# A change to a kernel

A Trainium2 kernel in raw Bass. Each change is traced through the code before it is run; then its result is given, and at the end why.

## The inputs

From the reference program:

~~~python
D_MODEL = 1024
BATCH = 1
SEQ = 512
DEPTH = 2
GRID_W = 64
CTX_LEN = 256
N_EVEN = (DEPTH + 1) // 2
N_ODD = DEPTH // 2
RNN_WIDTH = D_MODEL // 2
LRU_HEADS = 8
LRU_HEAD_DIM = RNN_WIDTH // LRU_HEADS
LRU_CONV = 4
LRU_C = 8.0
LRU_A_MIN = 0.9
LRU_A_MAX = 0.999
HYENA_WIDTH = D_MODEL // 2
HYENA_ORDER = 2
HYENA_SHORT_CONV = 3
FILTER_EMB = 33
FILTER_HIDDEN = 64
HYENA_DECAY_TARGET = 1e-2
HYENA_FAST_PCT = 0.3
HYENA_SLOW_PCT = 1.5
HYENA_SHIFT = 0.05
IN_WIDTH = 2 * RNN_WIDTH + (HYENA_ORDER + 1) * HYENA_WIDTH
CONF_KERNEL = 31
N_EXPERTS = 16
EC_CAPACITY = 2
EXPERT_FF = 1024
N_MOD = 6
EPS = 1e-6
DEPTH_2 = 1
N_MIXERS = 4
MIX_WIDTH = 256
HEAD_DIM = 64
N_HEADS = 4
NORM_EPS = 1e-6
NEG_INF = -1e30
GDN_CONV = 4
GDN_CHUNK = 64
SG_CHUNK = 128
SG_GROUPS = 4
SG_GROUP_DIM = MIX_WIDTH // SG_GROUPS
RWKV_DECAY_RANK = 64
RWKV_A_RANK = 64
RWKV_GN_EPS = 64e-5
RW_WIDTH = 3 * MIX_WIDTH + RWKV_DECAY_RANK + RWKV_A_RANK
NSA_KV_DIM = HEAD_DIM
NSA_CMP_LEN = 32
NSA_SEL_BLOCK = 64
def setup_inputs(seed=0):
    out = dict(first_inputs(seed))
    for name, value in second_inputs(seed + 1).items():
        if name != "x":
            out[name + "_2"] = value
    return out
def setup_inputs(seed=0):
    import zlib
    import numpy as np
    out = dict(_drawn_inputs(seed))
    spreads = {}
    factors = {'conv_a_b': 2.772,
     'lru_br': 51.932,
     'lru_bi': 27.395,
     'conv_b_b': 6.671,
     'filt_freq': 2.904,
     'cf_b1': 8.0,
     'cf_dw_b': 7.293,
     'cf_ln_b': 8.0,
     'cf_b2': 8.0,
     'sg_ln_gain_2': 4.685,
     'sg_ln_bias_2': 32.819,
     'sg_b_s_2': 3.004,
     'rw_w_up_2': 3.293,
     'rw_a0_2': 5.545,
     'rw_k_k_2': 136.26,
     'rw_k_a_2': 3.283,
     'rw_gn_bias_2': 8.0,
     'nsa_cmp_pos_2': 4.99,
     'gdn_norm_2': 2.736,
     'rw_gn_gain_2': 2.978}
    for name, (base, spread) in spreads.items():
        noise = np.random.default_rng([zlib.crc32(name.encode()), seed]).standard_normal(out[name].shape)
        drawn = base * np.exp(spread * noise) if base else spread * noise
        out[name] = jnp.asarray(drawn.astype(out[name].dtype))
    for name, factor in factors.items():
        out[name] = (out[name] * factor).astype(out[name].dtype)
    return out
~~~

## The kernel

This version passes the check below. Parts that the changes do not touch are left out, as marked.

~~~python
import itertools
import math
import numpy as np
import concourse.bass as bass
from concourse import mybir
F32 = mybir.dt.float32
ALU = mybir.AluOpType
ACT = mybir.ActivationFunctionType
AXX = mybir.AxisListType.X
P = 128
T = 512
D = 1024
KD = D // P
NT = T // P
TC = 256
NE = 16
NPAIR = NE // 2
# ... lines 18 to 38 left out
HALVES = [slice(0, 64), slice(64, 128)]
QKV, GZ, SU, SV, SZ, RK, RZ, NQ, NKV, NZ, NPROJ = 0, 6, 8, 10, 12, 14, 21, 23, 25, 28, 30
# ... lines 41 to 149 left out
        at = -(-nc.sbuf_base // 32) * 32
# ... lines 151 to 163 left out
        self.bank = [nc.alloc_psum_tensor(f"bank{i}", [P, 512], F32) for i in range(8)]
# ... lines 165 to 171 left out
    def up(self, sem, name=None, step=1):
# ... lines 173 to 178 left out
    def at(self, name):
        sem, value = self.known[name] if self.known else ("vector", 1)
        return self.sem(sem), value
    def vec(self, ins, name=None):
        ins.then_inc(*self.up("vector", name))
        self.nc.vector.wait_ge(self.sems["vector"], self.count["vector"])
    def act(self, ins, name=None):
        ins.then_inc(*self.up("scalar", name))
        self.nc.scalar.wait_ge(self.sems["scalar"], self.count["scalar"])
    def pool(self, ins, name):
        ins.then_inc(*self.up("pool", name))
    def mm(self, out, lhsT, rhs, start=True, stop=True):
        return self.nc.tensor.matmul(out, lhsT, rhs, start=start, stop=stop, skip_group_check=True)
# ... lines 192 to 245 left out
        ins = k.mm(k.bank[b][32 * g:32 * g + 32, 0:P], k.con("ones", 0, 32), src[:, g * P:(g + 1) * P], c == 0, c == kd - 1)
# ... lines 247 to 374 left out
def pair_scalar(k, f, name, i):
    k.nc.scalar.wait_ge(*k.at(f"{name}.a{i}"))
    k.act(k.nc.scalar.copy(f.u[:, 1 + i % 2, :], k.bank[f.banks[i % 2][0]][:, LOW]), f"{name}.p{i}")
# ... lines 378 to 494 left out
        ins = k.turn(k.bank[4 + g % 2][:, j * P:(j + 1) * P], rows[:, j * P:(j + 1) * P])
# ... lines 496 to 525 left out
        self.both = at.sb("filt_both", [P, RW])
# ... lines 527 to 535 left out
class Mixer:
    def __init__(self, k):
        at = Place(k.nc, k.base)
# ... lines 539 to 547 left out
        more = lru.then()
# ... lines 549 to 552 left out
        self.xz = [self.pr[:, 0:KR, :].rearrange("p c (q t) -> p c q t", q=2), more.sb("z_halves", [P, KR, 2, T // 2])]
# ... lines 554 to 624 left out
    t, bank = k.nc.tensor, k.bank
# ... lines 626 to 642 left out
    t, bank = k.nc.tensor, k.bank
# ... lines 644 to 671 left out
    v, bank, SPL = k.nc.vector, k.bank, k.SPL
# ... lines 673 to 721 left out
    v, bank, q, parts = k.nc.vector, k.bank, f.q, f.parts
# ... lines 723 to 784 left out
def kept_scalar(k, m, o, j):
    s, ps = k.nc.scalar, k.bank[j % 4]
    s.wait_ge(*k.at(f"sp.bins{o}.{j}"))
    if j == 0:
        k.act(s.copy(m.kf[:, o, 8, :], ps[:, :]))
    parts = P if j < 8 else 1
    k.act(s.copy(m.kf[0:parts, o, j, :], ps[0:parts, :]), f"sp.kept{o}.{j}")
# ... lines 792 to 803 left out
        ins = k.mm(k.bank[b][:, :], k.W[:, n % 2, c, :], k.H[:, c, :], c == 0, c == KD - 1)
# ... lines 805 to 811 left out
        ins = k.mm(k.bank[6][:, 0:TC], k.W[:, n % 2, c, :], m.xc[:, c, :], c == 0, c == KD - 1)
# ... lines 813 to 818 left out
def other_sync(k, m, u):
# ... lines 820 to 824 left out
    for i, (r, o) in enumerate(zip(HALVES, OTHERS)):
        p.dma_start(m.other[r, u % 2, 0:n], x[o, :]).then_inc(*k.up(f"other{u % 2}{i}", f"lu{u}.other{i}", 16))
def unit_tensor(k, m, u):
    t, bank = k.nc.tensor, k.bank
# ... lines 829 to 834 left out
    for d in range(2):
        w = 2 * (d * KR + c)
        for i, (r, o) in enumerate(zip(HALVES, OTHERS)):
# ... lines 838 to 841 left out
    s, bank = k.nc.scalar, k.bank
# ... lines 843 to 881 left out
    t, bank = k.nc.tensor, k.bank
# ... lines 883 to 893 left out
def hyena_turn_scalar(k, m, o):
    k.nc.scalar.wait_ge(*k.at(f"hy{o}.turned"))
    k.nc.scalar.wait_ge(*k.at("lu7.done"))
    for q in range(4):
        k.act(k.nc.scalar.copy(m.zt[:, q, :], k.bank[q][:, :]), f"hy{o}.time{q}")
def hyena_bins_tensor(k, m, o):
    t, bank = k.nc.tensor, k.bank
# ... lines 901 to 911 left out
    v, bank, kf, sd = k.nc.vector, k.bank, m.kf, m.sd
# ... lines 913 to 925 left out
    t, bank = k.nc.tensor, k.bank
# ... lines 927 to 968 left out
        ins = k.mm(k.bank[4 + i % 4][:, :], out_weights(k, m, i % 3)[:, c, :], m.pr[:, 4 + c, :], c == 0, c == KD - 1)
# ... lines 970 to 1000 left out
def mixer0_sync(k, m, experts):
# ... lines 1002 to 1019 left out
    p.dma_start(k.C[:, NFIRST:], a["consts"][:, NFIRST:NKEPT]).then_inc(*k.up("consts_more", "consts.more", 16))
# ... lines 1021 to 1030 left out
def mixer0_tensor(k, m, experts):
# ... lines 1032 to 1051 left out
            unit_tensor(k, m, UNIT_AFTER[n])
        if n in ROWS_BEHIND:
            next(rows)
    for o in range(2):
        hyena_turn_tensor(k, m, o)
        next(rows, None)
        block_tensor(k, 16 + 2 * o, 6, f"in{14 + 2 * o}.out")
        next(rows, None)
        hyena_bins_tensor(k, m, o)
        next(rows, None)
        block_tensor(k, 17 + 2 * o, 7, f"in{15 + 2 * o}.out")
        next(rows, None)
        hyena_back_tensor(k, m, o)
        next(rows, None)
    out_tensor(k, m, experts)
    t.wait_ge(*k.at("consts.more"))
    fence(k, "layer0", "tensor")
def mixer0_vector(k, m, experts):
    v = k.nc.vector
    opening_vector(k, m, m.filters)
    rows_vector(k, 1, k.mrow)
    rows = adaln_vector(k, 2 * KD, NEARLY)
    for n in range(KR):
        v.wait_ge(*k.at(f"cc{n}.mm"))
        dwconv_vector(k, m.ra[:, n, :], k.bank[6][:, 0:TC], TC, "conv_a_w", n, KR, 4, 1, "conv_a_b", n,
                      f"cc.conv{n}")
        v.wait_ge(*k.at(f"in{n}.mm"))
        dwconv_vector(k, m.pr[:, KR + n, :], k.bank[7][:, :], T, "conv_a_w", n, KR, 4, 1, "conv_a_b", n, f"cx.conv{n}")
        if n >= 2:
            for d in range(2):
                unit_vector(k, m, n - 2, d)
        if n == 0:
            mods_vector(k, 1)
    chains = {4: [(2, 0), (2, 1)], 5: [(3, 0), (3, 1)]} | {6 + 2 * i + d: [(4 + i, d)] for i in range(KR) for d in range(2)}
    for n in range(KR, 16):
        v.wait_ge(*k.at(f"in{n}.mm"))
        c = n - KR
        dwconv_vector(k, m.pr[:, 8 + c, :], k.bank[6 + n % 2][:, :], T, "conv_b_w", c, 12, 3, 1, "conv_b_b", c, f"in{n}.out")
        if c < KR:
            folded_vector(k, m, 0, c)
        for u, d in chains.get(n, ()):
            unit_vector(k, m, u, d)
        if n in ROWS_BEHIND:
            next(rows)
    next(rows)
    next(rows)
    hyena_products_vector(k, m, 0)
    next(rows)
    next(rows)
    for c in range(KR):
        hyena_out_vector(k, m, 0, c)
        folded_vector(k, m, 1, c)
    hyena_products_vector(k, m, 1)
    all_steps(rows)
    for c in range(KR):
        gated_vector(k, m, c)
    for c in range(KR):
        hyena_out_vector(k, m, 1, c)
    out_vector(k, m, experts)
    v.wait_ge(*k.at("consts.more"))
    fence(k, "layer0", "vector")
def gated_vector(k, m, c):
    k.nc.vector.wait_ge(*k.at(f"in{16 + c}.out"))
    k.vec(k.nc.vector.tensor_tensor(m.pr[:, KR + c, :], m.pr[:, KR + c, :], m.pr[:, c, :], ALU.mult), f"ya{c}")
def mixer0_scalar(k, m):
    s = k.nc.scalar
    opening_scalar(k, m, m.filters)
    for j in range(9):
        kept_scalar(k, m, 1, j)
    s.wait_ge(*k.at("rate"))
    for u in range(2 * KR):
        unit_scalar(k, m, u)
    for o in range(2):
        hyena_turn_scalar(k, m, o)
        for c in (2 * o, 2 * o + 1):
            s.wait_ge(*k.at(f"in{16 + c}.mm"))
            k.act(s.activation(m.pr[:, c, :], k.bank[6 + c % 2][:, :], ACT.Gelu_apprx_tanh), f"in{16 + c}.out")
    root_table_scalar(k)
    for c in range(KD):
        square_scalar(k, "e0.n", c, k.H[:, c, :], k.X[:, c, :], f"wo.out{c}")
# ... lines 1132 to 1137 stand in the diff
        self.layer, self.name = layer, f"e{layer}"
        low = at.sb("experts" + L, [P, NRING - 3 - layer, 4, FF])
        ring = [low[:, n, :, :] for n in range(NRING - 3 - layer)]
        self.ht = at.sb("h_tm" + L, [P, NT, D])
        if layer:
            ring.insert(4, at.sb("experts_high" + L, [P, 4, FF])[:, :, :])
        self.told = at.sb("probs" + L, [P, NT, NE + 1])
        self.pb = self.told[:, :, 0:NE]
        self.sl = at.sb("slots" + L, [P, NT, NE])
        work = k.W[:, 0, :, :].rearrange("p k c -> p (k c)")
        self.left = work[0:3 * NE, 0:T].rearrange("p (s t) -> p s t", s=2)
        self.best = work[0:3 * NE, 512:512 + CAP]
        self.late, self.both = work[0:NE, 576:576 + CAP], work[0:NE, 640:640 + CAP]
        self.bar, self.over = work[0:NE, 704:705], work[0:NE, 705:706]
        self.bars = work[0:NE, 768:768 + P]
        self.overs = work[0:NE, 896:896 + P]
        self.mark = work[:, 0:2 * NT * NE].rearrange("p (n q e) -> p n q e", n=NT, q=2)
        self.pm = at.sb("pick" + L, [P, NT, 2, CAP])
        self.pt, self.tok = k.R, k.mrow
        self.place = k.nc.alloc_sbuf_tensor_at("place" + L, [P, 1], mybir.dt.uint32, offset=at.next)
        at.next += 32
        self.gate = at.sb("gate" + L, [P, 2, 2])
        self.yy = at.sb("y" + L, [P, D])
        self.pm0 = self.yy[:, 0:512].rearrange("p (n e c) -> p n e c", n=NT, e=2)
        top = Place(k.nc, (k.nc.sbuf_usable_end - 2336) // 32 * 32 if layer else k.spare - 2336)
        self.rt = top.sb("router" + L, [P, KD, NE])
        self.sh = top.sb("router_shift" + L, [P, NE])
        self.raw = top.sb("raw" + L, [P, P + NE])
        self.rs = top.sb("roots" + L, [P, NT])
        self.rg = (Place(k.nc, k.cond) if layer else top).sb("router_gain" + L, [P, KD + 1, 32])
        late = Place(k.nc, k.spare)
        assert at.next <= late.next
        spare = late.sb("spare" + L, [P, 4, FF])
        self.hst = late.sb("hs_t" + L, [P, 2, 4, P])
        assert layer == 0 or late.next <= k.nc.sbuf_usable_end
        self.xs = k.W[:, 1, :, :]
        self.ring = [spare[:, :, :]] + ring
        self.ring += [k.H[:, :, :].rearrange("p (k c) t -> p k (c t)", k=4), k.slot[:, :, :]]
# ... lines 1176 to 1182 stand in the diff
        i, q, e, j = self.order[n]
        return f"{self.name}.down{i}.{e}.{j}" if q == 2 else f"{self.name}.up{i}.{e}.{j}.{q}"
def router_sync(k, m):
    k.nc.sync.dma_start(m.rt[:, :, :], k.a["router"][m.layer].rearrange("p (k e) -> p k e", k=KD)).then_inc(
        *k.up("router", f"{m.name}.router", 16))
def unit_sync(k, m, n, h=None):
    i, q, e, j = m.order[n]
    dst = m.ring[n % NRING]
    if q == 2:
        src = k.a["exp_w2"][m.layer].rearrange("i f j p (k c) -> i f j p k c", k=4)[i, e, j]
    else:
        src = k.a[f"exp_w{q}"][m.layer].rearrange("e j p (k f) -> e j p k f", k=4)[2 * i + e, j]
    if h is None:
        k.nc.sync.dma_start(dst, src).then_inc(*k.up(f"ring{n % NRING}", f"{m.name}.w{n}", 16))
    else:
        c = slice(2 * h, 2 * h + 2)
        k.nc.sync.dma_start(dst[:, c, :], src[:, c, :]).then_inc(*k.up(f"half{h}{n % 2}", f"{m.name}.w{n}.{h}", 16))
def experts_sync(k, m, early):
    p, last = k.nc.sync, len(m.order)
    for n in range(last - 2):
        if n in early:
            continue
        if n in m.halved:
            for h in range(2):
                p.wait_ge(*k.at(f"{m.name}.begun" if h == 0 else m.used(n - NRING)))
                unit_sync(k, m, n, h)
            continue
        if n == NRING - 1:
            p.wait_ge(*k.at(f"{m.name}.pick0"))
        elif n >= NRING:
            p.wait_ge(*k.at(m.used(n - NRING)))
        unit_sync(k, m, n)
    for h in range(2):
        for n in (last - 2, last - 1):
            if h == 0:
                p.wait_ge(*k.at(m.used(n - NRING)))
            unit_sync(k, m, n, h)
def landed(k, m, n, halves=range(2)):
    if n in m.halved:
        for h in halves:
            k.nc.tensor.wait_ge(*k.at(f"{m.name}.w{n}.{h}"))
    else:
        k.nc.tensor.wait_ge(*k.at(f"{m.name}.w{n}"))
def router_vector(k, m):
    v = k.nc.vector
    gain_vector(k, 2, "norm2_g", 8 * m.layer, m.layer, 32)
    k.vec(v.memset(m.rg[:, :, :], 0.0))
    k.vec(v.memset(m.rg[:, KD, NE:32], 1.0))
    v.wait_ge(*k.at(f"{m.name}.router"))
    shift = k.MOD[:, m.layer, 24:24 + KD, 0].unsqueeze(2).broadcast_to([P, KD, NE])
    k.vec(v.tensor_tensor(m.rg[:, 0:KD, 0:NE], m.rt[:, :, :], shift, ALU.mult))
    k.vec(v.tensor_reduce(m.sh[:, :], m.rg[:, 0:KD, 0:NE].rearrange("p k e -> p e k"), AXX, ALU.add))
    k.vec(v.tensor_tensor(m.rg[:, 0:KD, 0:NE], m.rt[:, :, :], k.GA[:, 2, :].unsqueeze(2).broadcast_to([P, KD, NE]), ALU.mult),
          f"{m.name}.gains")
def route_sums_tensor(k, m, c, squares):
    t, b = k.nc.tensor, k.bank[2]
    t.wait_ge(*k.at(f"{m.name}.n.sq{c}"))
    if c == 0:
        t.wait_ge(*k.at(f"{m.name}.gains"))
    for left, src in ((m.rg[:, c, :], k.X[:, c, :]), (m.rg[:, KD, :], squares)):
        for g in range(4):
            ins = k.mm(b[32 * g:32 * g + 32, 0:P], left, src[:, g * P:(g + 1) * P], c == 0 and src is not squares,
                       c == KD - 1 and src is squares)
    if c == 0:
        ins = k.mm(b[:, P:P + NE], k.con("ones"), m.sh[:, :], False, True)
    ins.then_inc(*k.up("tensor", f"{m.name}.n.sum{c}"))
def route_tensor(k, m):
    t, bank, name = k.nc.tensor, k.bank, m.name
    t.wait_ge(*k.at(f"{name}.raw"))
    k.turn(bank[1][:, 0:P], m.raw[:, 0:P]).then_inc(*k.up("tensor", f"{name}.columns"))
    tokens_tensor(k, m, 0)
    tokens_tensor(k, m, 1)
    t.wait_ge(*k.at(f"{name}.softmax"))
    flat = m.sl.rearrange("p n e -> p (n e)")
    for n in range(NT // 2):
        ins = k.turn(bank[2][0:3 * NE, n * P:(n + 1) * P], flat[:, n * NE:(n + 3) * NE])
    ins.then_inc(*k.up("tensor", f"{name}.probs"))
    for n in range(2, NT):
        tokens_tensor(k, m, n)
    constants_tensor(k, 0, NSEARCH)
# ... lines 1263 to 1282 left out
    s, bank, name = k.nc.scalar, k.bank, m.name
# ... lines 1284 to 1295 left out
    v, bank, name, SM = k.nc.vector, k.bank, m.name, k.SM
# ... lines 1297 to 1346 left out
def places_tensor(k, m, i):
    t, b = k.nc.tensor, k.bank[7 if i else 5]
    t.wait_ge(*k.at(f"{m.name}.told" if i < 2 else f"{m.name}.pick{i}"))
    for n in range(NT):
        ins = k.mm(b[:, 0:NE + 1], picked(m, i)[:, n, :, :].rearrange("p e c -> p (e c)"), m.told[:, n, :], n == 0, n == NT - 1)
    ins.then_inc(*k.up("tensor", f"{m.name}.found{i}"))
def places_vector(k, m, i):
# ... lines 1354 to 1358 left out
    for e, r in enumerate(HALVES):
# ... lines 1360 to 1363 left out
def fetched(i):
    return i >= NPAIR - NFETCH
def rows_of(m, i):
    return m.ht[:, i - (NPAIR - NFETCH), :]
def rows_pool(k, m):
# ... lines 1369 to 1371 left out
    for i in range(NPAIR - NFETCH, NPAIR):
        g.wait_ge(*k.at(f"{m.name}.place{i}"))
        if i == NPAIR - NFETCH:
# ... lines 1375 to 1379 left out
def gather_tensor(k, m, i, h):
    t, b = k.nc.tensor, k.bank[6 + h]
    t.wait_ge(*k.at(f"{m.name}.gate{i}" if i else f"{m.name}.pick0"))
    if i == h == 0:
        for c in range(4):
            if c == 3:
                t.wait_ge(*k.at(f"{m.name}.xs0.0.0"))
            for n in range(NT):
                ins = k.mm(first_bank(k, c)[:, c * P:(c + 1) * P], m.ht[:, n, c * P:(c + 1) * P], picked(m, 0)[:, n, :, :],
                           n == 0, n == NT - 1)
            ins.then_inc(*k.up("tensor", f"{m.name}.first{c}"))
        return
    if fetched(i):
        t.wait_ge(*k.at(f"{m.name}.xr{i}"))
    for c in range(4 * h, 4 * h + 4):
        dst = b[:, (c % 4) * P:(c % 4 + 1) * P]
        if fetched(i):
            ins = k.turn(dst, rows_of(m, i)[:, c * P:(c + 1) * P])
        else:
            for n in range(NT):
                ins = k.mm(dst, m.ht[:, n, c * P:(c + 1) * P], picked(m, i)[:, n, :, :], n == 0, n == NT - 1)
    ins.then_inc(*k.up("tensor", f"{m.name}.gather{i}.{h}"))
def gather_scalar(k, m, i, h):
    first = i == h == 0
    if not first:
        k.nc.scalar.wait_ge(*k.at(f"{m.name}.gather{i}.{h}"))
    for c in range(4 * h, 4 * h + 4):
        if first:
            k.nc.scalar.wait_ge(*k.at(f"{m.name}.first{c}"))
        b = first_bank(k, c) if first else k.bank[6 + h]
        k.act(k.nc.scalar.activation(m.xs[:, c, :], b[:, (c % 4) * P:(c % 4 + 1) * P], ACT.Identity,
                                     bias=k.MOD[:, m.layer, 24 + c, 0:1], scale=k.GA[:, 2, c:c + 1]),
              f"{m.name}.xs0.0.{c}" if first else f"{m.name}.xs{i}.{h}" if c % 4 == 3 else None)
def up_tensor(k, m, i, e, between=None):
    t = k.nc.tensor
    for j in range(2):
        if e == 0 and i + j:
            t.wait_ge(*k.at(f"{m.name}.xs{i}.{j}"))
        for q, w in ((0, 1), (1, 3)):
            n = m.unit[i, w, e, j]
            landed(k, m, n)
            for c in range(4):
                if i == e == j == q == 0:
                    t.wait_ge(*k.at(f"{m.name}.xs0.0.{c}"))
                for f in range(2):
                    ins = k.mm(k.bank[2 - 2 * e + q][HALVES[f], :], m.xs[:, 4 * j + c, 64 * e:64 * e + 64],
                               m.ring[n % NRING][:, c, 512 * f:512 * f + 512], j + c == 0, j == 1 and c == 3)
                if n == 0 and c == 1:
                    ins.then_inc(*k.up("tensor", f"{m.name}.begun"))
            ins.then_inc(*k.up("tensor", m.used(n)))
            if between and j == q == 0:
                between()
def up_scalar(k, m, i, e):
    k.nc.scalar.wait_ge(*k.at(m.used(m.unit[i, 3, e, 1])))
    k.act(k.nc.scalar.activation(m.hs[:, e, :], k.bank[2 - 2 * e][:, :], ACT.Silu), f"{m.name}.silu{i}.{e}")
def up_vector(k, m, i, e):
    v = k.nc.vector
    v.wait_ge(*k.at(f"{m.name}.silu{i}.{e}"))
    k.vec(v.tensor_tensor(m.hs[:, e, :], m.hs[:, e, :], k.bank[3 - 2 * e][:, :], ALU.mult), f"{m.name}.hs{i}.{e}")
def hidden_tensor(k, m, i, e):
    t, bank = k.nc.tensor, k.bank
    t.wait_ge(*k.at(f"{m.name}.hs{i}.{e}"))
    for c in range(4):
        ins = k.turn(bank[2 + e][:, c * P:(c + 1) * P], m.hs[:, e, c * P:(c + 1) * P])
    ins.then_inc(*k.up("tensor", f"{m.name}.hidden{i}.{e}"))
def hidden_scalar(k, m, i, e):
    k.nc.scalar.wait_ge(*k.at(f"{m.name}.hidden{i}.{e}"))
    k.act(k.nc.scalar.copy(m.hst[:, e, :, :], fm3(k.bank[2 + e][:, :], 4)), f"{m.name}.hst{i}.{e}")
def scatter_bank(k, i, c):
    return k.bank[4 + c % (4 if i == NPAIR - 1 else 2)]
def scatter_tensor(k, m, i, chunks=range(KD)):
    t, back = k.nc.tensor, 4 if i == NPAIR - 1 else 2
    t.wait_ge(*k.at(f"{m.name}.pt{i}"))
    for c in chunks:
        t.wait_ge(*k.at(f"{m.name}.yy{i}.{c}"))
        if c >= back:
            t.wait_ge(*k.at(f"{m.name}.add{i}.{c - back}"))
        k.mm(scatter_bank(k, i, c)[:, :], m.yy[:, c * P:(c + 1) * P], m.pt[:, :]).then_inc(
            *k.up("tensor", f"{m.name}.scatter{i}.{c}"))
def scatter_vector(k, m, i, chunks=range(KD)):
    v = k.nc.vector
    for c in chunks:
        v.wait_ge(*k.at(f"{m.name}.scatter{i}.{c}"))
        k.vec(v.scalar_tensor_tensor(out=k.X[:, c, :], in0=scatter_bank(k, i, c)[:, :], scalar=k.MOD[:, m.layer, 40 + c, 0:1],
# ... lines 1464 to 1476 stand in the diff
    n = m.unit[i, 2, f, j]
    w = down_weights(m, n)
    landed(k, m, n, (g,))
    for c in range(4):
        for e in range(2):
            ins = k.mm(k.bank[1 + g][HALVES[e], 0:256], m.hst[:, e, c, 64 * j:64 * j + 64],
                       w[:, g, c, e, :], j + c == 0, j == 1 and c == 3)
# ... lines 1484 to 1490 stand in the diff
    o = 512 * f + 256 * g
    k.nc.scalar.wait_ge(*k.at(f"{m.name}.down{i}.{f}.1.{g}"))
# ... lines 1493 to 1498 stand in the diff
    gather_tensor(k, m, 0, 0)
# ... lines 1500 to 1527 stand in the diff
    behind(0)
    behind(1)
    down_part_tensor(k, m, i, 1, 0, 1)
    scatter_tensor(k, m, i, range(4, 6))
    behind(2)
    behind(3)
    down_part_tensor(k, m, i, 1, 1, 1)
    scatter_tensor(k, m, i, range(6, KD))
    for c in range(4, KD):
        behind(c)
    fence(k, m.name, "tensor")
def experts_vector(k, m, ahead=None):
    v = k.nc.vector
    route_vector(k, m)
    pick_vector(k, m, 0)
    pick_vector(k, m, 1)
    tell_vector(k, m)
    for i in range(NPAIR):
        if i and i + 1 < NPAIR:
            v.wait_ge(*k.at(f"{m.name}.found{i}" if fetched(i) else f"{m.name}.gather{i}.1"))
            pick_vector(k, m, i + 1)
# ... lines 1549 to 1559 stand in the diff
    if ahead:
        ahead()
    scatter_vector(k, m, NPAIR - 1)
    fence(k, m.name, "vector")
def experts_scalar(k, m, behind):
    s = k.nc.scalar
    route_scalar(k, m)
    gather_scalar(k, m, 0, 0)
    gather_scalar(k, m, 0, 1)
# ... lines 1569 to 1581 stand in the diff
    down_scalar(k, m, i, 0)
    for c in range(KD):
        if c in (2, 4):
            down_part_scalar(k, m, i, 1, c // 2 - 1)
        behind(c, f"{m.name}.add{NPAIR - 1}.{c}")
    fence(k, m.name, "scalar")
class Conformer:
    def __init__(self, k):
        at = Place(k.nc, k.base)
        self.wm = at.sb("cf_wmod", [P, 8, 2048])
        low, at = at.then(), Place(k.nc, k.base + 14 * 8192)
        self.fast = Pairs(k, low, "c2", ((0, 1), (6, 7)))
        self.q = low.sb("cf_parts", [P, T])
        self.v = low.sb("cf_value", [P, T])
        assert low.next <= at.next
        self.y = at.sb("cf_y", [P, KD, T])
        self.gs = at.sb("cf_sig", [P, T])
        self.u = at.sb("cf_in", [P, T])
        self.rows = at.sb("cf_rows", [P, 512])
SEVEN = (1, 2, 3, 5, 6, 7)
EXPAND_BANKS = ((6, 7), (0, 1))
def expand_sync(k, m):
    for i in range(KD):
        if i >= 2:
            k.nc.sync.wait_ge(*k.at(f"c1.d{i - 2}"))
        for e in range(2):
            k.nc.sync.dma_start(m.fast.w[i % 2][:, e, :, :], k.blocks("cf_w1", i + KD * (1 - e))).then_inc(
                *k.up(f"c1{i % 2}{e}", f"c1.w{i}.{e}", 16))
        yield
def expand_tensor(k, m, behind):
    t, f, x = k.nc.tensor, m.fast, k.H
    def product(dst, w, y, start=True):
        for c in range(4):
            ins = k.mm(dst, w[:, c, :], y[:, c, :], start and c == 0, c == 3)
        return ins
    for i in range(KD):
        a, b = (k.bank[n] for n in EXPAND_BANKS[i % 2])
        w0, w1 = f.w[i % 2][:, 0, :, :], f.w[i % 2][:, 1, :, :]
        s1, s2, s3, s4 = (f.s[:, i % 2, n, :, :] for n in range(4))
        t1, t2, t3, t4 = (f.t[:, n, :, :] for n in range(4))
        for e in range(2):
            t.wait_ge(*k.at(f"c1.w{i}.{e}"))
        if i >= 2:
            t.wait_ge(*k.at(f"c1.gate{i - 2}"))
            t.wait_ge(*k.at(f"c1.out{i - 2}"))
        if i in SEVEN:
            product(a[:, LOW], w0[:, 0:4, :], x[:, 0:4, LOW])
            t.wait_ge(*k.at(f"c1.s{i}"))
            product(a[:, UPPER], s2, t2, False).then_inc(*k.up("tensor", f"c1.a{i}"))
            product(b[:, LOW], s1, t1)
            product(b[:, UPPER], s3, t3, False).then_inc(*k.up("tensor", f"c1.b{i}"))
            t.wait_ge(*k.at(f"c1.p{i}"))
            product(a[:, LOW], w0[:, 4:8, :], x[:, 4:8, LOW], False).then_inc(*k.up("tensor", f"c1.c{i}"))
            t.wait_ge(*k.at(f"c1.q{i}"))
            product(b[:, LOW], s4, x[:, 4:8, UPPER], False)
            product(b[:, UPPER], w1[:, 4:8, :], t4, False).then_inc(*k.up("tensor", f"c1.d{i}"))
        else:
            for c in range(KD):
                if i == 0:
                    t.wait_ge(*k.at(f"c0.shifted{c}"))
                ins = k.mm(a[:, :], w0[:, c, :], x[:, c, :], c == 0, c == KD - 1)
            ins.then_inc(*k.up("tensor", f"c1.a{i}"))
            for c in range(KD):
                ins = k.mm(b[:, :], w1[:, c, :], x[:, c, :], c == 0, c == KD - 1)
            ins.then_inc(*k.up("tensor", f"c1.d{i}"))
        behind(i)
def expand_scalar(k, m):
    s, f, gs = k.nc.scalar, m.fast, m.gs
    for i in range(KD):
        a, b = (k.bank[n] for n in EXPAND_BANKS[i % 2])
        bias = k.vector_of("cf_b1", KD + i)
        s.wait_ge(*k.at(f"c1.a{i}"))
        if i in SEVEN:
            k.act(s.copy(f.u[:, 1:3, :].rearrange("p e t -> p (e t)"), a[:, :]), f"c1.p{i}")
            s.wait_ge(*k.at(f"c1.b{i}"))
            k.act(s.copy(m.q[:, :], b[:, :]), f"c1.q{i}")
            s.wait_ge(*k.at(f"c1.c{i}"))
            s.wait_ge(*k.at(f"c1.mult{i - 1}"))
            k.act(s.activation(gs[:, LOW], a[:, LOW], ACT.Sigmoid, bias=bias))
            s.wait_ge(*k.at(f"c1.open{i}"))
# ... lines 1662 to 1719 left out
    t, bank = k.nc.tensor, k.bank
# ... lines 1721 to 1778 left out
    v, bank = k.nc.vector, k.bank
# ... lines 1780 to 1810 left out
        at = Place(k.nc, k.base)
# ... lines 1812 to 1827 left out
        self.at, self.til, self.qt, self.aq, self.kh = (d.sb("delta_" + n, [P, 4, T]) for n in ("at", "til", "qt", "aq", "kh"))
# ... lines 1829 to 1831 left out
        self.z3, self.up = self.ys[:, 4, :], self.ys[:, 5, 0:256]
# ... lines 1833 to 1898 left out
def fast_scalar(k, m):
    s, early = k.nc.scalar, early_scalar(k, m)
    s.wait_ge(*k.at("small.mm"))
    k.act(s.copy(m.sl[:, :], k.bank[6][0:96, :]), "small.raw")
    for i in range(1, NPAIRS):
# ... lines 1904 to 1907 left out
        k.act(s.copy(m.fu[:, 1 + i % 2, :], a[:, LOW]), f"w2.p{i}")
        next(early, None)
        s.wait_ge(*k.at(f"w2.c{i}"))
        k.act(s.copy(m.pj[:, 2 * i, LOW], a[:, LOW]), f"w2.c11.{i}")
# ... lines 1912 to 2006 left out
class Gates:
    def __init__(self, k, m):
        PJ = m.pj
# ... lines 2010 to 2039 left out
        ins = k.mm(b[:, :], w[:, c, :], k.H[:, c, :], c == 0, c == KD - 1)
# ... lines 2041 to 2094 left out
def gate_pair_scalar(k, g, i):
# ... lines 2096 to 2103 left out
    k.act(s.copy(g.p, k.bank[3][:, LOW]), f"gates.p{i}")
# ... lines 2105 to 2200 left out
        ins = k.mm(k.bank[b][32 * g:32 * g + 32, 0:P], m.heads[:, 32 * i:32 * i + 32], src[:, g * P:(g + 1) * P], i == 0, last)
# ... lines 2202 to 2218 left out
def head_square_scalar(k, name, after, dst, src, scale=1.0):
# ... lines 2220 to 2230 left out
def tile_products_tensor(k, name, b, left, right):
    for n in range(NCH):
        for r in HALVES:
# ... lines 2234 to 2236 left out
def to_rows_tensor(k, name, b, src, dst=HALVES):
    for n in range(NCH):
        for r, o in zip(HALVES, dst):
# ... lines 2240 to 2242 left out
def to_rows_scalar(k, name, b, dst):
    yield
    k.nc.scalar.wait_ge(*k.at(f"{name}.turned"))
    k.act(k.nc.scalar.copy(dst, k.bank[b][:, :]), f"{name}.rows")
def squares_of(m):
    return m.kh[:, 0, :], m.kh[:, 1, :], m.bv[:, 0, :], m.bv[:, 1, :]
def gdn_prepare_tensor(k, m, filler):
    t, bank, PJ, SL = k.nc.tensor, k.bank, m.pj, m.sl
# ... lines 2251 to 2264 left out
    for p in range(2):
        q, key, val = PJ[:, p, :], PJ[:, 2 + p, :], PJ[:, 4 + p, :]
# ... lines 2267 to 2279 left out
        yield from tile_products_tensor(k, f"gp{p}.kk", 0, key, key)
        t.wait_ge(*k.at(f"gp{p}.bv.rows"))
        yield from tile_products_tensor(k, f"gp{p}.kq", 1, key, q)
# ... lines 2283 to 2306 left out
def gdn_prepare_vector(k, m):
    v, bank, PJ, SL, SM = k.nc.vector, k.bank, m.pj, m.sl, k.SM
# ... lines 2309 to 2321 left out
    for p in range(2):
        q, key, val = PJ[:, p, :], PJ[:, 2 + p, :], PJ[:, 4 + p, :]
# ... lines 2324 to 2336 left out
        k.vec(v.scalar_tensor_tensor(out=m.til[:, p, :], in0=key, scalar=-1.0, in1=B, op0=ALU.mult, op1=ALU.mult))
        k.vec(v.tensor_tensor(m.til[:, p, :], m.til[:, p, :], BB, ALU.mult))
        k.vec(v.tensor_tensor(E, E, key, ALU.mult), f"gp{p}.kh")
# ... lines 2340 to 2381 left out
def rwkv_prepare_tensor(k, m):
    t, bank, PJ = k.nc.tensor, k.bank, m.pj
# ... lines 2384 to 2389 left out
    for p in range(2):
        r, key, val = PJ[:, RK + p, :], PJ[:, RK + 2 + p, :], PJ[:, RK + 4 + p, :]
# ... lines 2392 to 2412 left out
        yield from tile_products_tensor(k, f"rp{p}.m2", 6, key, m.til[:, 2 + p, :])
        yield from tile_products_tensor(k, f"rp{p}.m3", 4, aa, m.qt[:, 2 + p, :])
        t.wait_ge(*k.at(f"rp{p}.at"))
        yield from tile_products_tensor(k, f"rp{p}.m4", 5, key, m.qt[:, 2 + p, :])
def rwkv_prepare_scalar(k, m):
    s, bank, PJ = k.nc.scalar, k.bank, m.pj
# ... lines 2419 to 2444 left out
def rwkv_prepare_vector(k, m):
    v, bank, PJ = k.nc.vector, k.bank, m.pj
# ... lines 2447 to 2450 left out
    for p in range(2):
        r, key, val = PJ[:, RK + p, :], PJ[:, RK + 2 + p, :], PJ[:, RK + 4 + p, :]
# ... lines 2453 to 2459 left out
        k.vec(v.scalar_tensor_tensor(out=kk, in0=key, scalar=k.vector_of("rw_k_k_2", p), in1=bank[6][:, :], op0=ALU.mult, op1=ALU.mult))
        k.vec(v.tensor_scalar(e, aa, 1.0, k.vector_of("rw_k_a_2", p), ALU.subtract, ALU.mult))
        k.vec(v.scalar_tensor_tensor(out=key, in0=e, scalar=1.0, in1=key, op0=ALU.add, op1=ALU.mult))
        k.vec(v.tensor_tensor(aa, aa, kk, ALU.mult))
        k.vec(v.scalar_tensor_tensor(out=e, in0=r, scalar=k.vector_of("rw_r_k_2", p), in1=key, op0=ALU.mult, op1=ALU.mult),
# ... lines 2465 to 2479 left out
        k.vec(v.tensor_tensor(kk, key, lw, ALU.mult), f"rp{p}.kv")
# ... lines 2481 to 2484 left out
        k.vec(v.tensor_tensor(key, key, L, ALU.mult), f"rp{p}.scaled")
# ... lines 2486 to 2535 left out
OTHERS = HALVES[::-1]
# ... lines 2537 to 2539 left out
def solved(p):
    return HALVES if p == STAYS else OTHERS
class Deltas:
    def __init__(self, k, m):
        PJ = m.pj
        self.tm, self.tt, self.mm = (PJ[:, n:n + 4, :] for n in (8, 12, 16))
# ... lines 2546 to 2549 left out
def products_tensor(k, *products):
    last = {}
    for n in range(NCH):
        c = slice(n * CH, (n + 1) * CH)
        for name, b, left, right, halves, start in products:
            for r, o in zip(HALVES, halves):
# ... lines 2556 to 2574 left out
def turned_blocks_tensor(k, d, p):
# ... lines 2576 to 2579 left out
    if p != STAYS:
        for r, o in zip(HALVES, solved(p)):
            k.mm(k.bank[TURNED_BANK[p]][o, :], k.con("i64")[r, :], lt[r, p, :])
    for n in range(NCH):
        c = slice(n * CH, (n + 1) * CH)
        for r in HALVES:
            ins = k.mm(k.bank[ROWS_BANK[p]][r, c], lt[r, p, c], k.con("i64")[r, :])
    ins.then_inc(*k.up("tensor", f"lv0.turned{p}"))
def levels_tensor(k, m, d, filler):
# ... lines 2589 to 2593 left out
    def second(lv, p):
        t.wait_ge(*k.at(f"lv{lv}.mm{p}"))
        return f"lv{lv}.t{p}", ROWS_BANK[p], d.mm[:, p, :], d.tt[:, p, :], HALVES, True
# ... lines 2597 to 2600 left out
    def moved(lv, p):
        t.wait_ge(*k.at(f"lv{lv}.mm{p}"))
        for r, o in zip(HALVES, OTHERS):
# ... lines 2604 to 2631 left out
def levels_scalar(k, m, d, filler):
    s = k.nc.scalar
    for lv in range(1, LEVELS):
        for p in range(4):
            s.wait_ge(*k.at(f"lv{lv}.m{p}"))
            k.act(s.copy(d.mm[:, p, :], k.bank[ROWS_BANK[p]][:, :]), f"lv{lv}.mm{p}")
# ... lines 2638 to 2663 left out
def chunks_tensor(k, m, d, filler):
    t, bank = k.nc.tensor, k.bank
    for n in range(NCH):
        c = slice(n * CH, (n + 1) * CH)
        t.wait_ge(*k.at(f"ch.state{n}"))
        for p in range(4):
            o = slice(p * HD, (p + 1) * HD)
            for r, x in zip(HALVES, OTHERS):
# ... lines 2672 to 2679 left out
        for p in range(4):
            o = slice(p * CH, (p + 1) * CH)
            for r in HALVES:
# ... lines 2683 to 2687 left out
        for p in range(4):
            for r, x in zip(HALVES, OTHERS):
# ... lines 2690 to 2693 left out
        for p in range(4):
            o = slice(p * CH, (p + 1) * CH)
            for r in HALVES:
# ... lines 2697 to 2699 left out
        for p in range(4):
            o = slice(p * CH, (p + 1) * CH)
            for r in HALVES:
                ins = k.mm(ob[r, o], d.ur[r, p, :], m.aq[r, p, c], False, True)
        ins.then_inc(*k.up("tensor", f"ch.o{n}"))
def chunks_scalar(k, m, d, filler):
    s = k.nc.scalar
    for n in range(NCH):
# ... lines 2708 to 2711 left out
        for p, y in enumerate((0, 1, 4, 5)):
            k.act(s.copy(m.ys[:, y, c], ob[:, p * CH:(p + 1) * CH]), f"ch.y{n}" if p == 3 else None)
def chunks_vector(k, m, d, filler):
    v, bank = k.nc.vector, k.bank
# ... lines 2716 to 2734 left out
def spatial_tensor(k, m, filler):
    t, bank, PJ = k.nc.tensor, k.bank, m.pj
# ... lines 2737 to 2759 left out
    for c in range(2):
        for j, r in enumerate(HALVES):
            k.mm(fm3(bank[4 + c][r, :], NT), k.con("ones", 0, 64, 0, 1),
                 m.bs[:, 2 * c + j, :].unsqueeze(1).broadcast_to([1, NT, P]), True, False)
        for n in range(NT):
            for j, r in enumerate(HALVES):
# ... lines 2766 to 2790 left out
    v, bank, PJ = k.nc.vector, k.bank, m.pj
# ... lines 2792 to 2813 left out
def keys_tensor(k, m):
    t, bank, PJ = k.nc.tensor, k.bank, m.pj
# ... lines 2816 to 2821 left out
        ins = k.turn(b[:, 256:352], m.sl[:, n * P:(n + 1) * P], 96)
# ... lines 2823 to 2829 left out
    for j in range(32):
        for r in HALVES:
# ... lines 2832 to 2836 left out
    for r in HALVES:
# ... lines 2838 to 2852 left out
def keys_vector(k, m):
    v, bank, PJ = k.nc.vector, k.bank, m.pj
# ... lines 2855 to 2858 left out
    for c in range(2):
        for e, r in enumerate(HALVES):
# ... lines 2861 to 2895 left out
def scores_tensor(k, m, n):
    t, bank = k.nc.tensor, k.bank
# ... lines 2898 to 2905 left out
    for e, r in enumerate(HALVES):
        k.mm(score_banks(k, n, e)[0][:, 0:n1 * P], q[r, :], m.ks[r, 0:n1 * P])
    for e, r in enumerate(HALVES):
        _, b, o = score_banks(k, n, e)
        k.mm(b[:, o:o + n2 * P], q[r, :], m.kw[r, (c + 1 - n2) * P:(c + 1) * P], o == 0)
    for e, r in enumerate(HALVES):
        ins = k.mm(score_banks(k, n, e)[1][:, 384:384 + NCMP], q[r, :], m.kc[r, 0:NCMP], n >= 2)
    ins.then_inc(*k.up("tensor", f"at{n}.scores"))
def turned_weights_tensor(k, m, n):
    t, bank = k.nc.tensor, k.bank
# ... lines 2916 to 2925 left out
def mixed_tensor(k, m, n):
    t, bank = k.nc.tensor, k.bank
# ... lines 2928 to 2934 left out
    for j, (o, w, val) in enumerate(blocks):
        for e, r in enumerate(HALVES):
# ... lines 2937 to 2961 left out
    v, bank = k.nc.vector, k.bank
# ... lines 2963 to 3021 left out
def turned_weights_scalar(k, m, n):
# ... lines 3023 to 3025 left out
    for e in range(2):
        bb, pt = (k.bank[4 + 2 * e], k.bank[5 + 2 * e]), m.pt[:, e, :]
        s.wait_ge(*k.at(f"at{n}.turned{e}"))
        for o in range(0, j + 1, 4):
            w, rows = min(4, j + 1 - o), NCMP if o == j else P
            k.act(s.copy(pt[0:rows, o * P:(o + w) * P], bb[o // 4][0:rows, 0:w * P]), f"at{n}.pt{e}" if o + 4 > j else None)
# ... lines 3032 to 3057 left out
        ins = k.mm(k.bank[4 * (c % 2) + q][:, :], m.wm[:, c % 2, 2 * q + i, :], m.ys[:, 2 * q + i, :], i == 0, i == 1)
# ... lines 3059 to 3092 left out
    t, bank = k.nc.tensor, k.bank
# ... lines 3094 to 3097 left out
        ins = k.mm(bank[6][0:96, :], k.W[:, 0, c, 0:96], k.X[:, c, :], c == 0, c == KD - 1)
# ... lines 3099 to 3171 left out
        ins = k.mm(k.bank[3][32 * g:32 * g + 32, 0:P], e.rg[:, c, :], k.H[:, c, g * P:(g + 1) * P], c == 0, c == KD - 1)
    ins.then_inc(*k.up("tensor", f"n1.sum{c}"))
def two_norms_vector(k):
    v, bank, r = k.nc.vector, k.bank, k.RT[:, 0, :]
# ... lines 3176 to 3186 left out
    v, bank = k.nc.vector, k.bank
# ... lines 3188 to 3194 left out
    v, bank = k.nc.vector, k.bank
# ... lines 3196 to 3225 left out
def build(nc, a, known):
# ... lines 3227 to 3259 left out
    p.wait_ge(*k.at(experts1.used(max(n for n in range(len(experts1.order)) if n % NRING == NRING - 1))))
# ... lines 3261 to 3276 left out
def arrange(inp):
# ... lines 3278 to 3308 left out
    f["exp_w2"] = A["exp_w2"].reshape(2, NPAIR, 2, 2, 4, P, 2, 2, 256).transpose(0, 1, 6, 3, 5, 7, 4, 2, 8).reshape(
        2, NPAIR, 2, 2, P, 4 * FF)
# ... lines 3311 to 3347 left out
~~~

## The check

Each version is built for the chip and then run in the instruction-level simulator with its race detector on. The run must end, and the outputs must be finite and agree with the reference within bounds. A version can fail by a data race, a semaphore race, a deadlock, NaN or inf, wrong values, a read of memory that it has not written, or a refusal by the build. The simulator fills memory that was never written with NaN and refuses most reads of bytes that still belong to an earlier tile.

## Change 1, to the kernel above

~~~diff
--- before.py
+++ after.py
@@ -1132,6 +1132,8 @@
     s.wait_ge(*k.at("consts.more"))
     fence(k, "layer0", "scalar")
 NEARLIER = (0, 1, 2, 3, 4, 7)
+def held(i):
+    return i == NPAIR - 2
 class Experts:
     def __init__(self, k, layer):
         L, at = f"_{layer}", Place(k.nc, k.base)
@@ -1176,7 +1178,7 @@
         self.hs = k.SQ
         up = [(i, q, e, j) for i in range(NPAIR) for e in range(2) for j in range(2) for q in (1, 3)]
         down = [(i, 2, f, j) for i in range(NPAIR) for f in range(2) for j in range(2)]
-        self.order = sorted(up + down, key=lambda x: x[0])
+        self.order = sorted(up + down, key=lambda x: 2 * x[0] + (x[1] == 2) * (2.5 if held(x[0]) else 1))
         self.unit = {x: n for n, x in enumerate(self.order)}
         self.halved = (NRING, len(self.order) - 2, len(self.order) - 1)
     def used(self, n):
@@ -1464,13 +1466,15 @@
                                      in1=k.X[:, c, :], op0=ALU.mult, op1=ALU.add), f"{m.name}.add{i}.{c}")
 def down_weights(m, n):
     return m.ring[n % NRING].rearrange("p k c -> p (k c)").rearrange("p (g c e t) -> p g c e t", g=2, c=4, e=2)
+def down_bank(k, i, f):
+    return k.bank[6 + f if held(i) else f]
 def down_tensor(k, m, i, f, j):
     n = m.unit[i, 2, f, j]
     w = down_weights(m, n)
     landed(k, m, n)
     for c in range(4):
         for e in range(2):
-            ins = k.mm(k.bank[f][HALVES[e], :].rearrange("p (g t) -> p g t", g=2), m.hst[:, e, c, 64 * j:64 * j + 64],
+            ins = k.mm(down_bank(k, i, f)[HALVES[e], :].rearrange("p (g t) -> p g t", g=2), m.hst[:, e, c, 64 * j:64 * j + 64],
                        w[:, :, c, e, :], j + c == 0, j == 1 and c == 3)
     ins.then_inc(*k.up("tensor", m.used(n)))
 def down_part_tensor(k, m, i, f, j, g):
@@ -1484,7 +1488,7 @@
     ins.then_inc(*k.up("tensor", f"{m.name}.down{i}.{f}.{j}.{g}"))
 def down_scalar(k, m, i, f):
     k.nc.scalar.wait_ge(*k.at(f"{m.name}.down{i}.{f}.1"))
-    k.act(k.nc.scalar.copy(m.yy[:, 512 * f:512 * f + 512], k.bank[f][:, :]))
+    k.act(k.nc.scalar.copy(m.yy[:, 512 * f:512 * f + 512], down_bank(k, i, f)[:, :]))
     for c in range(4 * f, 4 * f + 4):
         k.here_as(f"{m.name}.yy{i}.{c}", "scalar")
 def down_part_scalar(k, m, i, f, g):
@@ -1493,6 +1497,11 @@
     k.act(k.nc.scalar.copy(m.yy[:, o:o + 256], k.bank[1 + g][:, 0:256]))
     for c in range(o // P, o // P + 2):
         k.here_as(f"{m.name}.yy{i}.{c}", "scalar")
+def downs_tensor(k, m, i, quarters):
+    k.nc.tensor.wait_ge(*k.at(f"{m.name}.hst{i}.1"))
+    for f in quarters:
+        for j in range(2):
+            down_tensor(k, m, i, f, j)
 def experts_tensor(k, m, behind):
     t, bank = k.nc.tensor, k.bank
     route_tensor(k, m)
@@ -1500,28 +1509,33 @@
     def rest():
         gather_tensor(k, m, 0, 1)
         places_tensor(k, m, 0)
-    for i in range(NPAIR):
-        more = i + 1 < NPAIR
+    for i in range(NPAIR - 1):
         up_tensor(k, m, i, 0, None if i else rest)
-        if more:
-            places_tensor(k, m, i + 1)
+        places_tensor(k, m, i + 1)
         if i:
             scatter_tensor(k, m, i - 1, range(4))
         up_tensor(k, m, i, 1)
         hidden_tensor(k, m, i, 0)
         if i:
             scatter_tensor(k, m, i - 1, range(4, 6))
-        if more:
-            gather_tensor(k, m, i + 1, 0)
+        gather_tensor(k, m, i + 1, 0)
         hidden_tensor(k, m, i, 1)
         if i:
             scatter_tensor(k, m, i - 1, range(6, KD))
-        if more:
-            gather_tensor(k, m, i + 1, 1)
-        t.wait_ge(*k.at(f"{m.name}.hst{i}.1"))
-        for f in range(2 if more else 1):
-            for j in range(2):
-                down_tensor(k, m, i, f, j)
+        gather_tensor(k, m, i + 1, 1)
+        if not held(i):
+            downs_tensor(k, m, i, range(2))
+    i = NPAIR - 1
+    up_tensor(k, m, i, 0)
+    up_tensor(k, m, i, 1)
+    downs_tensor(k, m, i - 1, range(2))
+    for e in range(2):
+        hidden_tensor(k, m, i, e)
+    scatter_tensor(k, m, i - 1, range(4))
+    t.wait_ge(*k.at(f"{m.name}.hst{i}.1"))
+    down_tensor(k, m, i, 0, 0)
+    scatter_tensor(k, m, i - 1, range(4, KD))
+    down_tensor(k, m, i, 0, 1)
     down_part_tensor(k, m, i, 1, 0, 0)
     scatter_tensor(k, m, i, range(4))
     down_part_tensor(k, m, i, 1, 1, 0)
@@ -1549,11 +1563,11 @@
         up_vector(k, m, i, 0)
         if i + 1 < NPAIR:
             places_vector(k, m, i + 1)
-        if i:
+        if i and not held(i - 1):
             scatter_vector(k, m, i - 1, range(4))
         up_vector(k, m, i, 1)
         if i:
-            scatter_vector(k, m, i - 1, range(4, KD))
+            scatter_vector(k, m, i - 1, range(KD) if held(i - 1) else range(4, KD))
         else:
             places_vector(k, m, 0)
         give_vector(k, m, i)
@@ -1569,13 +1583,16 @@
     for i in range(NPAIR):
         up_scalar(k, m, i, 0)
         up_scalar(k, m, i, 1)
+        if i and held(i - 1):
+            down_scalar(k, m, i - 1, 0)
+            down_scalar(k, m, i - 1, 1)
         hidden_scalar(k, m, i, 0)
         if i + 1 < NPAIR:
             gather_scalar(k, m, i + 1, 0)
         hidden_scalar(k, m, i, 1)
         if i + 1 < NPAIR:
             gather_scalar(k, m, i + 1, 1)
-        if i + 1 < NPAIR:
+        if i + 1 < NPAIR and not held(i):
             down_scalar(k, m, i, 0)
             down_scalar(k, m, i, 1)
     root_table_scalar(k)
~~~

### Trace

1. The diff, hunk by hunk.
 - `held(i)`: true only for i = 6 (NPAIR = 8).
 - `self.order`: a new sort key, which changes the unit numbers, ring slots `n % NRING` and DMA order.
 - `down_bank`: the down products of pair 6 move from banks 0/1 to 6/7, in `down_tensor` and `down_scalar`.
 - `downs_tensor`: a helper that waits `hst{i}.1` and then runs the down products.
 - `experts_tensor`: the loop now covers i = 0..6. Pair 6 skips its downs. The tail runs up 7, downs 6, hidden 7, scatter 6 and down 7.
 - `experts_vector`: all of scatter 6 comes after `up_vector(7, 1)`.
 - `experts_scalar`: `down_scalar(6, 0/1)` moves after `up_scalar(7, 1)`.

2. Unit order. Up keys are 2i and down keys 2i+1, except pair 6 down, 12 + 2.5 = 14.5. Pair 7 up is 14 and pair 7 down is 15. Each pair has 8 up and 4 down units. Pairs 0..5 fill 0..71, up 6 is 72..79, up 7 is 80..87, down 6 is 88..91 and down 7 is 92..95. The stable sort keeps (f, j) order. Tensor consumes up 7, down 6, down 7, the same order. The last two units are still (7,2,1,0) and (7,2,1,1), so `halved` still names the split ones. This closes.

3. Could the ring deadlock? `experts_sync` waits `used(n - NRING)` before unit n. Units are consumed in numeric order, so each wait names a unit that tensor finishes without needing n. The names `down6.f.j` are still published by `down_tensor`. The value of NRING is in a part left out, but this argument does not need it.

4. Banks 6/7 for down 6. Their last users are gather 7: `gather_tensor(k, m, 7, h)` writes bank 6 + h and `gather_scalar` reads it, publishing `xs7.0` and `xs7.1`. `up_tensor(7, 0)` waits both, `t.wait_ge(*k.at(f"{m.name}.xs{i}.{j}"))` for j = 0 and 1, before downs 6. The places result of pair 7 in bank 7 comes before `gate7`, which gather 7 waits for; the body of `places_vector` is left out. Later, scatter 7 uses banks 6 and 7 for c = 2, 3 after `yy7.c`, which scalar publishes after `down_scalar(6, 1)`. This closes.

5. `hst` and `hs` over the longer life. Downs 6 read `m.hst` during pair 7. Its next writer is `hidden_scalar(7, 0)`, which waits `hidden7.0`, incremented by a tensor transpose behind downs 6. The Trainium skill's TensorE page says matmuls start and complete in program order, so those reads are done. `up_scalar(7, 0)` overwrites `m.hs[:, 0, :]` after the last up matmul of e = 0 for pair 7, which is behind both hidden 6 transposes. Both close.

6. Waits that go with the removed block. The old loop ended every pair with `t.wait_ge(*k.at(f"{m.name}.hst{i}.1"))` before its downs, so it also preceded the next pair's up. For i = 6 the new loop skips `downs_tensor`, and that wait moves behind `up_tensor(7, 0)` and `up_tensor(7, 1)`. What did it protect besides `hst`? `hidden_tensor(6, e)` writes bank 2 + e, so e = 1 writes bank 3. `hidden_scalar(6, 1)` reads all of bank 3: `k.act(k.nc.scalar.copy(m.hst[:, e, :, :], fm3(k.bank[2 + e][:, :], 4)), ...)`. `up_tensor(7, 0)` writes `k.bank[2 - 2 * e + q]`, so q = 0 is bank 2 and q = 1 is bank 3.

7. Is the bank 3 read ordered before that write some other way? Scalar order for i = 6 is `hidden_scalar(6, 0)` (`hst6.0`), `gather_scalar(7, 0)` (`xs7.0`), `hidden_scalar(6, 1)` (`hst6.1`), `gather_scalar(7, 1)` (`xs7.1`). Tensor order after `hidden_tensor(6, 1)` is scatter 5 for c = 6, 7, gather 7 half 1, then up 7.
 - j = 0: tensor waits `xs7.0`. This covers `hst6.0`, so bank 2 is safe, but it precedes `hst6.1`.
 - q = 0 writes bank 2. Then q = 1 waits only `landed` for unit 81 and writes bank 3 with start, clearing and overwriting it.
 - `xs7.1`, the first up wait that covers `hst6.1`, comes only at j = 1, after those eight bank 3 matmuls.

8. Other waits in that stretch.
 - Scatter 5 waits `pt5`, `yy5.6`, `yy5.7`, `add5.4` and `add5.5`. The yy values are older scalar work. The adds are vector work whose stream waits silu, places and scatter names, never `hst6.1`.
 - `gather_tensor(7, 1)` waits `gate7`, which vector publishes around `places_vector(7)`, before `up_vector(6, 1)`. If pair 7 is fetched it also waits `xr7`, pool work that starts from `place7`.
 - Unit 81 has landed after `used(81 - NRING)`, a tensor increment.
 None carries `hst6.1`. The bank 3 read by scalar and the bank 3 write by tensor are left unordered. The Trainium skill's PSUM page says that two engines on one bank and quadrant at once collide with no arbitration, and asks for a semaphore guard by bank.

9. Do earlier pairs share it? For i = 0..5 `downs_tensor` waits `hst{i}.1` before the next `up_tensor`. Only the step 6 to 7 loses the guard, in both expert layers.

10. Banks in the tail. `up_tensor(7, 1)` writes banks 0/1, last read by silu and hs of pair 6, e = 1. `hidden_tensor(6, 1)` waited `hs6.1`, so this closes. Hidden 7 writes banks 2 and 3 after `hs7.0` and `hs7.1`. Down 7 f = 0 uses bank 0 after `hst7.1`, which follows silu 7.1. The down parts use banks 1 and 2, whose reads by `hs7.1` and `hst7.0` are covered.

11. `yy` and progress. Scatter 6 for c = 0..3 and 4..7 precedes `down_tensor(7, 0, 1)`, on whose increment `down_scalar(7, 0)` overwrites `yy`. Scalar waits silu inputs, then `down6.f.1`, with no need for hidden 7. Tensor then waits `hs7.0` and `hs7.1`, which vector gives before scatter 6. Vector reaches scatter 6 with tensor free to supply it. No cycle appears.

12. Weighing. The only fault found is in PSUM bank 3: scalar's copy for `hst6.1` against tensor's first q = 1 up matmul of pair 7. Timing may separate them, since eight bank 2 matmuls come first, so values may well be right. Yet no semaphore path orders them, and a race detector judges the ordering. The forecast is a data race at the start of up 7, met first in layer 0.

Verdict before the run: it fails with a data race (chance of passing: 10 in 100).

### Result

The version failed with a data race.

~~~text
PsumBankConflict: PSUM bank conflict (core 0): PE WRITE(bank3) and the earlier Activation READ(bank3) both use PSUM bank 3, partitions 0-31, and nothing orders them: the earlier instruction is Activation instruction #288 and engine PE is only synchronized with Activation instructions through #287.
Prior Instruction I-5087 : ACT TensorCopy wait:S[tensor]>=321 out=[dt.float32@hs_t_0_91_set+512:[[1024, 128], [1, 512]]] in=[dt.float32@bank3_set:[[512, 128], [1, 512]]]  update:S[scalar]++1
Current Instruction I-8858 :  PE Matmult wait:S[ring1]>=144 out=[dt.float32@bank3_set:[[512, 64], [1, 512]]] in=[dt.float32@experts_0_77_set:[[28672, 128], [1, 512]], dt.float32@wring_set+1024:[[2048, 128], [1, 64]]] start_tensor_calc=True stop_tensor_calc=False tile_size=(128, 64) tile_position=(0, 0) 
~~~

## Trying a fix

Steps 6 to 8 found this fault. Activation #288 is the bank 3 read behind `hst6.1`; the PE write waiting on `ring1` >= 144 is unit 81's first matmul, `q == 1`, while PE knows scalar only through #287. The repair is to restore the `hst6.1` wait before `up_tensor(7, 0)`.

~~~diff
--- before.py
+++ after.py
@@ -1527,4 +1527,5 @@
             downs_tensor(k, m, i, range(2))
     i = NPAIR - 1
+    t.wait_ge(*k.at(f"{m.name}.hst{i - 1}.1"))
     up_tensor(k, m, i, 0)
     up_tensor(k, m, i, 1)
~~~

The added wait orders scalar's bank 3 copy before any up matmul of pair 7, in both layers. It cannot close a cycle: `hst6.1` needs only `gather7.0` and `hidden6.1`, already issued by tensor. No count or address moves, and the downs stay held. The remaining risk is a second fault hidden by the first, likely in left-out code that reuses ring slots or banks by the old unit order. Chance of passing: 88 in 100.

The patched version passed the check.

The run confirms that the added wait orders the bank 3 pair; the patched version was not run on a chip. It cures the fault and keeps pair 6's downs held. It gives up the overlap of eight bank 2 matmuls with the copy. A wait passed as `between` would keep that; no run tested it. The forecast's "needs only" omits `hidden6.0`, waited earlier in scalar's stream and also issued already.

## Why change 1 failed

The deciding rule is the one on the Trainium skill's PSUM page: guard by bank and quadrant. Before the change, the `hst{i}.1` wait ahead of each pair's downs kept the bank 3 read in `hidden_scalar(i, 1)` before the next pair's `up_tensor`. On a chip, eight bank 2 matmuls come first and may separate the accesses, but nothing guarantees it. An overlap would raise the collision error and corrupt the copy. Not run.

The trace in hindsight. The forecast before the first run was right. Steps 6, 7 and 8 decided the case, and they hold: what the removed wait protected, where `xs7.0` and `xs7.1` stand, and that no other wait carries `hst6.1`. Recounted: pair 7 up starts at unit 80, so q = 1 is unit 81, and 4 values of c times 2 of f give eight bank 2 matmuls first.

The first result settles the bank 3 pair and that `xs7.0` is the last scalar sync. The patched version supports steps 2 to 5, 10 and 11 as far as the simulator goes. Step 4 left the body of `places_vector` open, and step 8 leaned on unprinted pool and places lines. No run showed a second fault. The value of `NRING` is left out as well; `ring1` >= 144 is nine loads of 16, which fits unit 81 if `NRING` is 10 (units 1, 11, up to 81).

To carry over. When work that began with a wait is postponed past other work on the same engine, list every buffer and PSUM bank that the wait also freed, and check that a wait, an explicit drain or, between two matmuls (different row tiles in one bank and quadrant apart), TensorE's program order still puts each last reader or writer before the work now ahead of it.
